# A change to a kernel

A Trainium2 kernel in raw Bass. Each change is traced through the code before it is run; then its result is given, and at the end why.

## The inputs

From the reference program:

~~~python
D_MODEL = 2048
BATCH = 1
SEQ = 256
DEPTH = 1
HEAD_DIM = 128
GRID_W = 64
Q_BLOCK = 128
EPS = 1e-6
A_HEADS = D_MODEL // (2 * HEAD_DIM)
A_KV_HEADS = A_HEADS // 4
A_GROUP = A_HEADS // A_KV_HEADS
A_ROPE_THETA = 10000.0
AXIAL_DIM = HEAD_DIM // 2
B_VDIM = 2 * HEAD_DIM
B_HEADS = D_MODEL // (2 * B_VDIM)
PARTIAL_ROPE_DIM = HEAD_DIM // 4
PARTIAL_ROPE_THETA = 500000.0
A_Q = A_HEADS * HEAD_DIM
A_KV = A_KV_HEADS * HEAD_DIM
B_QK = B_HEADS * 2 * HEAD_DIM
B_V = B_HEADS * B_VDIM
D_IN = A_Q + 2 * A_KV + 2 * B_QK + B_V
D_MIX = A_Q + B_V
D_FF = 5632
DEPTH_2 = 2
CTX_LEN = 256
POOL_WIDTH = D_MODEL // 4
CONV_WIDTH = D_MODEL // 4
NA_WIDTH = D_MODEL - POOL_WIDTH - CONV_WIDTH
MIX_WIDTH = POOL_WIDTH + NA_WIDTH + CONV_WIDTH
POOL_WINDOWS = (2, 4, 8, 16)
POOL_GROUP = POOL_WIDTH // len(POOL_WINDOWS)
NA_HEAD_DIM = 64
NA_HEADS = NA_WIDTH // NA_HEAD_DIM
NA_KH = 8
NA_KW = 16
ROPE_THETA = 10000.0
CONV_K = 31
NORM_EPS = 1e-6
LN_EPS = 1e-5
OFF_A_V = 0
def setup_inputs(seed=0):
    out = dict(first_inputs(seed))
    for name, value in second_inputs(seed + 1).items():
        if name != "x":
            out[name + "_2"] = value
    return out
def setup_inputs(seed=0):
    import zlib
    import numpy as np
    out = dict(_drawn_inputs(seed))
    spreads = {}
    factors = {'ffn1_norm': 5.081,
     'mix_norm': 3.025,
     'a_q_norm': 8.0,
     'a_k_norm': 8.0,
     'b_q_norm': 4.934,
     'b_k_norm': 4.578,
     'b_subln': 5.887,
     'ffn2_norm': 8.0,
     'out_norm': 2.875,
     'ctx_2': 2.794,
     'b_mod_2': 8.0,
     'norm_g_2': 8.0,
     'pool_scale_2': 4.243,
     'na_rpb_2': 24.703,
     'conv_dw_b_2': 57.762,
     'conv_ln_g_2': 42.021,
     'conv_ln_b_2': 64.0,
     'conv_pw_b_2': 60.247,
     'final_norm_g_2': 21.201}
    for name, (base, spread) in spreads.items():
        noise = np.random.default_rng([zlib.crc32(name.encode()), seed]).standard_normal(out[name].shape)
        drawn = base * np.exp(spread * noise) if base else spread * noise
        out[name] = __import__('jax').numpy.asarray(drawn.astype(out[name].dtype))
    for name, factor in factors.items():
        out[name] = (out[name] * factor).astype(out[name].dtype)
    return out
~~~

## The kernel

This version passes the check below. Parts that the changes do not touch are left out, as marked.

~~~python
from contextlib import ExitStack
import numpy as np
import concourse.bass as bass
from concourse import mybir
F32 = mybir.dt.float32
F32R = mybir.dt.float32r
ACT = mybir.ActivationFunctionType
ALU = mybir.AluOpType
AX = mybir.AxisListType.X
P = 128
D = 2048
KT = D // P
L = 256
CH = 512
DFF = 5632
FT = DFF // P
EPS = 1e-6
LN_EPS = 1e-5
HD = 128
# ... lines 20 to 23 left out
GRID = 64
# ... lines 25 to 30 left out
LOOK = 2
RING = 4
# ... lines 33 to 56 left out
def bias_rows(rpb):
    q, k = np.arange(GRID)[:, None], np.arange(GRID)[None, :]
    first = np.clip(q - 8, 0, GRID - 16)
# ... lines 60 to 66 left out
        self.pieces, self.taken, self.groups, self.fulls, self.turns = pieces, taken, groups, fulls, turns
def build(nc, a, out, xs_dram):
    ctx = ExitStack()
    with ctx:
        sem_names = """raw0 raw1 raw2 raw3 hi_made lo_made pieces_used acc_done acc_taken tp_done tg_full tg_hi
# ... lines 72 to 78 left out
        S = {n: ctx.enter_context(nc.semaphore(n)) for n in sem_names}
        base = (nc.sbuf_base + 63) // 64 * 64
        top = [base]
        def at(name, offset, shape, dt=F32):
            top[0] = max(top[0], base + offset + 4 * int(np.prod(shape[1:])))
            return nc.alloc_sbuf_tensor_at(name, shape, dt, offset=base + offset)
        K1 = 1024
# ... lines 86 to 89 left out
        Q = 96 * K1
# ... lines 91 to 114 left out
        gbc = at("gbc", Q + 99 * K1, [P, 4, P])
        lamv = at("lamv", Q + 101 * K1, [P, 4, P])
        sub_bc = at("sub_bc", Q + 103 * K1, [P, L])
        ogc = at("ogc", Q + 104 * K1, [P, CH])
# ... lines 119 to 124 stand in the diff
        qkvg = at("qkvg", Q, [P, 4, 4, 2 * CH])
        ca = at("ca", Q, [P, 5, 4, CH])
        pmat = at("pmat", Q + 40 * K1, [P, 2, 4, L])
        wpool = at("wpool", Q + 48 * K1, [P, 4, P])
        psc = at("psc", Q + 50 * K1, [P, CH])
        pdT = at("pdT", Q + 52 * K1, [P, 4, 2 * L])
        gatb = at("gatb", Q + 48 * K1, [P, 2, D])
        fgain = at("fgain", Q + 64 * K1, [P, D])
# ... lines 133 to 170 left out
        zv = keep("zv", [P, 6])
# ... lines 172 to 191 left out
        acc = [ctx.enter_context(nc.psum_tensor(f"acc{i}", [P, CH], F32)) for i in range(4)]
# ... lines 193 to 195 left out
        phases = {}
        total = [0, 0, 0, 0, 0]
        def phase(name, pieces, taken, groups, fulls=0, turns=None):
# ... lines 199 to 218 left out
        CA = ((10, 0), (11, 1), (0, 3), (1, 4), (12, 2))
        for ly in range(2):
# ... lines 221 to 231 left out
        TG = ((1, 0, 0, 0), (1, 1, 2, 1), (0, 0, 8, 0), (2, 0, 4, 1), (2, 1, 6, 0), (3, 0, 18, 1), (3, 1, 20, 0),
# ... lines 233 to 248 left out
        def o_done_at(eng, ph, n, t):
            if t == 0:
                eng.wait_ge(S["acc_done"], ph.done + n + 1)
            else:
                eng.wait_ge(S["pieces_used"], ph.pieces + O_END[n])
# ... lines 254 to 263 left out
        def spot(g):
            m, q = divmod(g, 4)
            return 2 * m + q % 2, q // 2
        def kt_of(n):
            u, half = spot(n)
            return 2 * u + half
        def gate_at(nt, c, j):
            at_ = ((0, 8), (0, 9), (1, 3), (1, 4), (1, 7), (1, 8), (2, 3), (2, 4)) if nt == 4 else \
                ((0, 8), (1, 3), (2, 3), (3, 3))
            return [at_.index((c, j))] if (c, j) in at_ else []
        def strip_of(nt, i):
# ... lines 275 to 284 stand in the diff
            return raw[:, u % RING, half * CH:(half + 1) * CH]
        def hi_piece(act, g):
            u, half = spot(g)
            if half == 0:
                act.wait_ge(S[f"raw{u % RING}"], 16 * (u // RING + 1))
            wait(act, "pieces_used", g + 1 - RING)
            act.activation(hi[:, g % RING, :], raw_piece(g), ACT.Copy).then_inc(S["hi_made"], 1)
        def lo_piece(dve, g):
            dve.wait_ge(S["hi_made"], g + 1)
            dve.tensor_tensor(lo[:, g % RING, :], raw_piece(g), hi[:, g % RING, :].bitcast(F32),
                              ALU.subtract).then_inc(S["lo_made"], 1)
        def mm3(pe, bank, act_hi, act_lo, slot, start, stop):
            pe.matmul(bank, act_hi, hi[:, slot, :], start=start, stop=False)
            pe.matmul(bank, act_lo, hi[:, slot, :], start=False, stop=False)
            return pe.matmul(bank, act_hi, lo[:, slot, :], start=False, stop=stop)
        def o_lo(kt, cols):
            return oT_lo[kt // 8][:, kt % 8, cols]
        def chunk_pieces(pe, src, nt, p0, kts, bank, free, after=None, before=None, apart=False, between=None):
            def product(j, t):
# ... lines 304 to 306 left out
                last = mm3(pe, bank[t][:], src(0, kt, t), src(1, kt, t), (p0 + j) % RING, j == 0, j == kts - 1)
                if j == kts - 1 and t < nt - 1:
                    last.then_inc(S["acc_done"], 1)
                if t == nt - 1:
                    last.then_inc(S["pieces_used"], 1)
            joint = kts - RING if apart else kts
            for j in range(joint):
                if before:
                    before(j)
                pe.wait_ge(S["lo_made"], p0 + j + 1)
# ... lines 317 to 320 left out
            for t in range(nt if apart else 0):
                for j in range(joint, kts):
                    if t == 0:
                        pe.wait_ge(S["lo_made"], p0 + j + 1)
# ... lines 325 to 329 left out
        def gate_done(eng, ph, c, half, t):
            if t == 0:
                eng.wait_ge(S["acc_done"], ph.done + 2 * c + half + 1)
            else:
                eng.wait_ge(S["pieces_used"], ph.pieces + 32 * c + 30 + 2 * half)
        def bank_done(eng, ph, nt, c, t, kts=16):
            if t < nt - 1:
                eng.wait_ge(S["acc_done"], ph.done + (nt - 1) * c + t + 1)
            else:
                eng.wait_ge(S["pieces_used"], ph.pieces + kts * (c + 1))
# ... lines 340 to 353 left out
        def pair_cols(lap, u, off, width):
            first = lap * P + (u * P + off)
            return slice(first, first + width)
        def na_laps(eng, step, nt):
            U = len(kinds_of(nt))
# ... lines 359 to 370 left out
        win2 = [wide_view(a["w_in_2"], ly) for ly in range(2)]
# ... lines 372 to 382 left out
        def _(sp):
            def unit(g, src):
                wait(sp, "lo_made", 4 * ((g - RING) // 2) + g % 2 + 3 if g >= RING else 0)
                sp.dma_start(raw[:, g % RING, :].rearrange("p (j n) -> p j n", j=2), src).then_inc(S[f"raw{g % RING}"], 16)
# ... lines 387 to 392 left out
            def load_gu(w, ph, mod, x_before={}):
                for i in range(FC):
                    for u in range(16):
                        if i == 0 and u in x_before:
                            x_load(x_before[u])
                        unit(ph.pieces // 2 + 16 * i + u, w[i, u])
                        if u in GU_MODS:
                            if (mod, i, u) == (MODS, 0, GU_MODS[0]):
                                sp.wait_ge(S["pieces_used"], ph.pieces)
                            mod_load(mod + 6 * i + GU_MODS.index(u))
            def load_down(w, ph, mod):
                for i in range(4):
                    for u in range(DK // 2):
                        unit(ph.pieces // 2 + 22 * i + u, w[i, u])
                        if 22 * i + u in D_MODS:
                            mod_load(mod + D_MODS.index(22 * i + u))
# ... lines 409 to 414 stand in the diff
                        unit(ph.pieces // 2 + 8 * (at + i) + u, w[first + i, u])
            def x_load(c):
                sp.dma_start(x1[:, :, c * CH:(c + 1) * CH], x_v[:, :, c * CH:(c + 1) * CH]).then_inc(S[f"x_in{c}"], 16)
            x_load(0)
            load_gu(gu[0], phases["g1"], 0, {2: 1, 4: 2, 6: 3})
            load_down(down[0], phases["d1"], 6 * FC)
            for k, c in enumerate(ORDER):
                load_wide(win1, phases["i1"], c, 1, False, k)
            o_unit = phases["o1"].pieces // 2
            for c, kt0, n in O_PARTS:
                for u in range(n // 2):
                    unit(o_unit, wout1[c, kt0 // 2 + u])
                    o_unit += 1
            load_gu(gu[1], phases["g2"], MODS)
            load_down(down[1], phases["d2"], MODS + 6 * FC)
# ... lines 430 to 442 stand in the diff
                last = phases[f"mx{ly}"]
                sp.wait_ge(S["pieces_used"], last.pieces)
                sp.dma_start(cpw[:], a["conv_pw_2"][ly].rearrange("(k p) n -> p k n", p=P)).then_inc(S["cf_in"], 16)
                sp.dma_start(cpb[:], row_bc(a["conv_pw_b_2"][ly:ly + 1, :], CH)).then_inc(S["cf_in"], 16)
# ... lines 447 to 452 left out
                sp.dma_start(x4[:, 0:2, :], xs_v).then_inc(S["x4r_in"], 16)
                if ly == 0:
                    sp.dma_start(x4[:, 2:4, :], ctx_v).then_inc(S["x4r_in"], 16)
                load_wide(wout2[ly], phases[f"o2{ly}"], 0, 4, True)
            sp.wait_ge(S["y1_made"], 1)
            sp.dma_start(out_v[:, 1], x4[:, 1]).then_inc(S["y_out"], 16)
        @block.scalar
        def _(act):
# ... lines 461 to 476 left out
            def square_root(nt):
                norms[0] += 1
                act.wait_ge(S["var_made"], norms[0])
                act.activation(sd[:, 0:nt], rs[:, 0:nt], ACT.Sqrt).then_inc(S["sd_made"], 1)
            def x_hi(ph, v, c):
                for f in range(2):
                    act.wait_ge(S["tp_done"], ph.groups + 2 * c + f + 1)
# ... lines 484 to 507 left out
            def z_root(a, b):
                norms[0] += 1
                act.wait_ge(S["var_made"], norms[0])
                act.activation(zs[:, a:b], zv[:, a:b], ACT.Sqrt).then_inc(S["sd_made"], 1)
            def z_hi(ph, n, streams):
                kt = kt_of(n)
                act.wait_ge(S["tg_full"], ph.fulls + later(streams) + n + 1)
                for who in streams:
                    ins = act.activation(hT[0][:, kt, who * L:(who + 1) * L], tm2[:, n % 2, who * L:(who + 1) * L],
                                         ACT.Identity, bias=mB[:, who, kt:kt + 1])
                ins.then_inc(S["tg_hi"], 1)
            def gate_up(ph, ly, extra):
                def u_hi(c, f):
                    act.wait_ge(S["tp_done"], ph.groups + 2 * c + f + 1)
                    act.activation(uT[0][:, 4 * c + 2 * f:4 * c + 2 * f + 2, :], tp[f][:].rearrange("p (k n) -> p k n", n=L),
                                   ACT.Copy).then_inc(S["tg_hi"], 1)
                for c in range(FC):
# ... lines 525 to 530 left out
                    wait(act, "tp_done", ph.groups + 2 * c)
                    for t in range(2):
                        gate_done(act, ph, c, 0, t)
                        act.activation(ub[:, t], acc[t][:], ACT.Silu, scale=rs[:, t:t + 1]).then_inc(S["gate_act"], 1)
                return u_hi
            def stream(p0, chunks, kts=16, last=False, after=None):
                for c in range(chunks):
                    for j in range(LOOK, kts + (0 if last and c == chunks - 1 else LOOK)):
                        hi_piece(act, p0 + kts * c + j)
                        if after:
                            after(c, j)
# ... lines 542 to 713 left out
            def ca0_side(c, j):
                if c:
                    return
                if j < 16:
                    z_hi(phases["n40"], j, (0, 1))
                if j in (5, 7):
                    t = (5, 7).index(j)
                    act.wait_ge(S["rs_made"], 5)
                    act.activation(x4[:, t, 3 * CH:D], cst[:, t], ACT.Copy, scale=zs[:, t:t + 1])
# ... lines 723 to 731 stand in the diff
                        for t in range(2):
# ... lines 733 to 741 stand in the diff
                nt = NT[ly]
                z_side = (ca0_side, ca1_side)[ly]
                def ca_side(c, j, ly=ly, nt=nt, z_side=z_side):
                    z_side(c, j)
                    ph = phases[f"ca{ly}"]
                    if c in (2, 4) and 5 <= j < 5 + nt:
                        act.wait_ge(S["acc_taken"], ph.taken + c * nt)
                        t = j - 5
                        if c == 2:
                            act.activation(ca[:, 1, t], ca[:, 1, t], ACT.Sigmoid).then_inc(S["sig_made"], 1)
                        else:
                            act.activation(ca[:, 4, t], ca[:, 4, t], ACT.Silu).then_inc(S["ag_made"], 1)
                    if c == 3 and j in (2, 3, 8, 9):
                        k = (2, 3, 8, 9).index(j)
                        if k == 0:
                            act.wait_ge(S["pad_made"], 2 * (ly + 1))
                        act.wait_ge(S["yt_done"], 4 * ly + k + 1)
# ... lines 759 to 766 stand in the diff
                    z_side(0, n)
                stream(phases[f"ca{ly}"].pieces, 5, after=ca_side)
                def gate_c(c, j, ly=ly, nt=nt):
                    if c == 0 and 5 <= j < 5 + nt:
                        act.wait_ge(S["acc_taken"], phases[f"ca{ly}"].taken + 5 * nt)
                        act.activation(gC[:, j - 5], ca[:, 2, j - 5], ACT.Silu).then_inc(S["gc_made"], 1)
                for k, (nm_, _, n_, _) in enumerate(SEGS[ly]):
                    stream(phases[f"s{ly}{nm_}"].pieces, n_, after=gate_c if k == 0 else None)
                U = 6 if nt == 4 else 4
# ... lines 776 to 834 left out
                def o_hi(n, ly=ly, nt=nt):
                    ph = phases[f"mx{ly}"]
                    act.wait_ge(S["tp_done"], ph.turns + n + 1)
                    act.activation(hT[0][:, kt_of(n), 0:nt * P], o_bank(nt, n), ACT.Copy).then_inc(S["tg_hi"], 1)
                def o2_side(c, j, ly=ly, nt=nt):
                    if c == 0 and j < 16:
                        o_hi(j)
                    for i in gate_at(nt, c, j - 6):
                        who, k = strip_of(nt, i)
                        act.wait_ge(S["gs_done"], 8 * ly + i + 1)
                        act.activation(gatb[:, who, k * CH:(k + 1) * CH], cg[i % 2][:], ACT.Copy).then_inc(S["gs_taken"], 1)
# ... lines 846 to 872 left out
            act.activation(x4[:, 0], x4[:, 0], ACT.Copy, scale=zs[:, 0:1]).then_inc(S["y_made"], 1)
            act.wait_ge(S["y_made"], 1)
            act.dma_start(out_v[:, 0], x4[:, 0]).then_inc(S["y_out"], 16)
            act.wait_ge(S["y_out"], 32)
        @block.vector
        def _(dve):
# ... lines 879 to 881 left out
            def group_lo(g, dst, dst_hi, src):
                dve.wait_ge(S["tg_hi"], g + 1)
                dve.tensor_tensor(dst, src, dst_hi, ALU.subtract).then_inc(S["tg_lo"], 1)
            def sum_squares(nt):
# ... lines 886 to 889 left out
                dve.tensor_scalar(rs[:, 0:nt], ss[:, 0:nt], 1.0 / D, EPS, ALU.mult, ALU.add).then_inc(S["var_made"], 1)
# ... lines 891 to 893 left out
            def x_lo(ph, v, c):
                for f in range(2):
                    dve.wait_ge(S["tg_hi"], ph.groups + 2 * c + f + 1)
# ... lines 897 to 901 left out
                    ins.then_inc(S["tg_lo"], 1)
            def modulation(ly, c):
# ... lines 904 to 910 left out
                dve.scalar_tensor_tensor(out=mA[:, c], in0=mA[:, c], scalar=1.0, in1=vec[:, (3 + ly) * KT:(4 + ly) * KT],
                                         op0=ALU.add, op1=ALU.mult).then_inc(S["mods_made"], 1)
            def z_sums(a, b, n):
                sums[0] += n
                dve.wait_ge(S["sq_made"], sums[0])
                link(dve.tensor_reduce(zv[:, a:b], ssp[:, a:b], AX, ALU.add))
            def z_reciprocal(a, b):
                norms[0] += 1
                dve.wait_ge(S["sd_made"], norms[0])
                dve.reciprocal(zs[:, a:b], zs[:, a:b]).then_inc(S["rs_made"], 1)
            def z_diag(a, n, at=0):
                dve.wait_ge(S["rs_made"], norms[0])
                dve.tensor_tensor(sdg[:, at:at + n], ident[:].unsqueeze(1).broadcast_to([P, n, P]),
                                  zs[:, a:a + n].unsqueeze(2).broadcast_to([P, n, P]), ALU.mult).then_inc(S["s_diag"], 1)
            def z_full(ph, src, n, streams):
                f0 = ph.fulls + later(streams)
                wait(dve, "tg_lo", ph.groups - ph.fulls + f0 + n - 1)
                cols = slice(streams[0] * L, (streams[-1] + 1) * L)
                dve.tensor_tensor(tm2[:, n % 2, cols], src[:, kt_of(n), cols], cg[0][:, cols], ALU.mult)\
                   .then_inc(S["tg_full"], 1)
            def z_lo(ph, n, streams):
                kt = kt_of(n)
                dve.wait_ge(S["tg_hi"], ph.groups + later(streams) + n + 1)
                for who in streams:
                    cols = slice(who * L, (who + 1) * L)
                    ins = dve.scalar_tensor_tensor(out=hT[1][:, kt, cols], in0=tm2[:, n % 2, cols],
                                                   scalar=mB[:, who, kt:kt + 1], in1=hT[0][:, kt, cols].bitcast(F32),
                                                   op0=ALU.add, op1=ALU.subtract)
                ins.then_inc(S["tg_lo"], 1)
# ... lines 940 to 970 left out
            def down_take(ph, c, t):
                bank_done(dve, ph, 2, c, t, DK)
                xv = x1[:, t, c * CH:(c + 1) * CH]
                dve.scalar_tensor_tensor(out=xv, in0=acc[2 * (c % 2) + t][:], scalar=0.5, in1=xv, op0=ALU.mult,
                                         op1=ALU.add).then_inc(S["acc_taken"], 1)
            def down_proj(ph, ly, after, apart=False):
                for c in range(4):
                    for j in range(LOOK, DK + (0 if apart and c == 3 else LOOK)):
                        lo_piece(dve, ph.pieces + DK * c + j)
                        m, odd = divmod(DK * c + j - 3, 2)
                        if not odd and m in D_MODS:
                            mod_part(MODS * ly + 6 * FC + D_MODS.index(m))
# ... lines 983 to 990 stand in the diff
                            extra(c, j - LOOK)
                        if after:
                            after(c, j)
                    for t in range(nt):
                        bank_done(dve, ph, nt, c, t)
                        evac(c, t)
# ... lines 997 to 1000 left out
            dve.tensor_copy(vec[:], acc[0][:, 0:NV]).then_inc(S["cols_taken"], 1)
            for j in range(LOOK):
                lo_piece(dve, j)
# ... lines 1004 to 1062 left out
            def swapped(pos, t):
                nh, k, x = 4 if pos else 2, int(pos in (0, 3, 5)), qk_src(pos, t)
                for hf in range(2):
                    if pos < 3:
                        xv, rv = (v.rearrange("p (h b s n) -> p h b s n", b=2, s=2, n=32) for v in (x, rp2[:, 0:nh * HD]))
# ... lines 1068 to 1070 left out
                    else:
                        d0, d1 = 16 * hf, 16 * (1 - hf)
                        xv, rv = x.rearrange("p (h n) -> p h n", n=HD), rp2[:, 0:nh * 32].rearrange("p (h n) -> p h n", n=32)
# ... lines 1074 to 1076 left out
            def rotated(pos, t):
                nh, k, x = 4 if pos else 2, int(pos in (0, 3, 5)), qk_src(pos, t)
                xv = x.rearrange("p (h n) -> p h n", n=HD)
# ... lines 1080 to 1088 left out
            def k_scaled(pos, t):
                nh, c0 = (2, 0) if pos == 0 else (4, 4 * pos - 2)
                xv = qk_src(pos, t).rearrange("p (h n) -> p h n", n=HD)
# ... lines 1092 to 1214 left out
            def x_add(c, t):
                xv = x1[:, t, c * CH:(c + 1) * CH]
                dve.tensor_tensor(xv, acc[2 * (c % 2) + t][:], xv, ALU.add).then_inc(S["acc_taken"], 1)
# ... lines 1218 to 1240 left out
            def d2_side(c, j):
# ... lines 1242 to 1250 left out
                if c == 3 and j == 32:
                    z_sums(4, 6, 4)
                    dve.tensor_scalar(zv[:, 4:6], zv[:, 4:6], 1.0 / D, EPS, ALU.mult, ALU.add).then_inc(S["var_made"], 1)
# ... lines 1254 to 1260 left out
            def last_product(t):
                wait(dve, "acc_taken", phases["n40"].taken - 1 + t)
                dve.tensor_tensor(cst[:, t], x1[:, t, 3 * CH:D], ogc[:], ALU.mult).then_inc(S["w_made"], 1)
# ... lines 1264 to 1268 left out
            dve.scalar_tensor_tensor(out=zv[:, 2:4], in0=zv[:, 0:2], scalar=EPS, in1=zv[:, 2:4], op0=ALU.mult,
                                     op1=ALU.add).then_inc(S["var_made"], 1)
# ... lines 1271 to 1275 left out
            def z_first(ph, src, streams):
                z_full(ph, src, 0, streams)
                z_full(ph, src, 1, streams)
                z_lo(ph, 0, streams)
            def z_next(ph, src, j, streams):
                if j < 16:
                    z_full(ph, src, j, streams)
                if j <= 16:
                    z_lo(ph, j - 1, streams)
            z_first(phases["n40"], zst, (0, 1))
            def ca0_side(c, j):
                if c == 0:
                    if j == 9:
# ... lines 1289 to 1305 stand in the diff
                    z_full(ph, zst2, n, (1,))
                for n in ctx_kts(c, j, 1):
                    z_lo(ph, n, (1,))
# ... lines 1309 to 1318 stand in the diff
                    if c == 2 and 8 <= j < 8 + nt:
                        t = j - 8
                        dve.wait_ge(S["sig_made"], 4 * ly + t + 1)
                        dve.tensor_tensor(ca[:, 0, t], ca[:, 0, t], ca[:, 1, t], ALU.mult).then_inc(S["glu_made"], 1)
                    if c == 3 and j in (4, 5, 6, 7):
# ... lines 1324 to 1338 stand in the diff
                    def tap(i, s, c0=c0):
                        j = i + c0
                        dve.wait_ge(S["conv_step"], j * 16 + (132 * ly + s + 1))
                        c, kk = s % 4, s // 4
                        yv = yT[:, c, 0:ns_, bass.ds(j * 4 + kk, L)]
                        av = cv[:, c, 0:nt * P].rearrange("p (s n) -> p s n", n=L)
                        dve.scalar_tensor_tensor(out=av, in0=yv, scalar=dw[:, ly, bass.ds(j * 16 + s, 1)], in1=av,
                                                 op0=ALU.mult, op1=ALU.add).then_inc(S["conv_step"], 1)
                    def take4(i, t, c0=c0):
                        dve.tensor_copy(qkvg[:, c0 // 2, t, bass.ds(i * CH, CH)], acc[t][:]).then_inc(S["acc_taken"], 1)
                    stream(phases[f"s{ly}{nm_}"], n_, snt, take4, extra=tap)
# ... lines 1350 to 1355 left out
                dve.tensor_scalar(sv[:, 0:nt], mv[:, 0:nt, 1], LN_EPS, None, ALU.add).then_inc(S["z_made"], 1)
                dve.wait_ge(S["cf_sd"], ly + 1)
                link(dve.reciprocal(sv[:, 0:nt], sv[:, 0:nt]))
                U = 6 if nt == 4 else 4
# ... lines 1360 to 1363 left out
                def rope(p, r):
                    xv = qkvg[:, 0:2, 0:2, p * P:(p + 1) * P]
                    cv_, sn = (ropn[:, i].unsqueeze(1).broadcast_to([P, 2, 2, P]) for i in range(2))
                    if r == 0:
                        wait(dve, "st_dve", 8 * ly + p)
                        dve.tensor_tensor(rot[:, 0], xv, cv_, ALU.mult).then_inc(S["rot_made"], 1)
# ... lines 1370 to 1377 left out
                    else:
                        dve.wait_ge(S["rot_made"], 3 * (8 * ly + p + 1))
                        dve.wait_ge(S["cg_done"], cg0 + 2 * p)
                        dve.tensor_tensor(st[:, 0:4].rearrange("p (s t) n -> p s t n", s=2), rot[:, 0], rot[:, 1],
                                          ALU.add).then_inc(S["st_dve"], 1)
# ... lines 1383 to 1388 left out
                def na_max(lap, u):
                    dve.wait_ge(S["s_done"], lap * U + (16 + u0 + u + 1))
                    if kinds[u % U][1] < 2:
# ... lines 1392 to 1395 left out
                        first = (2 * (lap + u // U) + e) * 6 * GRID + (2 - 2 * t) * GRID
# ... lines 1397 to 1468 left out
                def o_low(n, ly=ly, nt=nt):
                    dve.wait_ge(S["tg_hi"], phases[f"mx{ly}"].groups + n + 1)
                    cols = slice(0, nt * P)
                    dve.tensor_tensor(hT[1][:, kt_of(n), cols], o_bank(nt, n), hT[0][:, kt_of(n), cols].bitcast(F32),
                                      ALU.subtract).then_inc(S["tg_lo"], 1)
                for n in range(LOOK):
                    o_low(n)
                def add_gated(i, t, ly=ly, nt=nt):
# ... lines 1477 to 1482 left out
                    dve.tensor_tensor(tm2[:, t % 2], acc[t][:], gatb[:, t // 2, cols], ALU.mult)\
                       .then_inc(S["tmp_made"], 1)
                    v = (16 if ly else 0) + t + 1 + nt * i
                    dve.wait_ge(S["tmp_made"], v)
                    xv = x4[:, t, cols]
                    dve.tensor_tensor(xv, tm2[:, t % 2], xv, ALU.add).then_inc(S["acc_taken"], 1)
                def o2_side(c, j, ly=ly, nt=nt):
# ... lines 1490 to 1500 left out
                    if ly == 0:
                        if c == 0 and j in (6, 9):
                            modulation(1, (6, 9).index(j))
                        if c == 3 and j == 15:
                            for t in range(2):
                                bank_done(dve, phases["o20"], 4, 3, t)
                                add_gated(3, t)
                            z_sums(0, 2, 14)
                            dve.tensor_scalar(zv[:, 0:2], zv[:, 0:2], 1.0 / D, EPS, ALU.mult, ALU.add)\
                               .then_inc(S["var_made"], 1)
                            z_reciprocal(0, 2)
                            z_diag(0, 2)
                            bank_done(dve, phases["o20"], 4, 3, 2)
                            add_gated(3, 2)
                    elif c and j in (9, 10):
# ... lines 1516 to 1527 stand in the diff
                w_tile(x4, fgain[:, 3 * CH:D], t, 3)
            z_sums(0, 2, 0)
            dve.tensor_scalar(zv[:, 0:2], zv[:, 0:2], 1.0 / D, EPS, ALU.mult, ALU.add).then_inc(S["var_made"], 1)
            z_reciprocal(0, 2)
            dve.wait_ge(S["rs_made"], norms[0])
            dve.wait_ge(S["w_made"], 16)
            dve.tensor_scalar(x4[:, 1], x4[:, 1], zs[:, 1:2], None, ALU.mult).then_inc(S["y1_made"], 1)
        @block.tensor
        def _(pe):
            def fill(bank, n):
                for _ in range(n):
                    pe.matmul(bank[:, 0:2 * P], ones[:], dw[:].rearrange("p a n -> p (a n)"), start=True, stop=True)
# ... lines 1540 to 1553 left out
            def begin(ph):
                pe.wait_ge(S["tg_lo"], ph.groups)
                wait(pe, "acc_taken", ph.taken)
            def x_turn(ph, c, ready=None):
                if ready:
                    ready()
                for f in range(2):
                    wait(pe, "tg_lo", ph.groups + 2 * c + f - 1 if c else ph.groups)
# ... lines 1562 to 1566 left out
            def h_ready(nph, kt):
                pe.wait_ge(S["tg_lo"], nph.groups + kt // 2 + 1)
            def gate_up(ph, nph, gates, turn):
                def u_turn(c):
                    pe.wait_ge(S["acc_taken"], ph.taken + 2 * c + 2)
                    pe.wait_ge(S["cols_taken"], 7)
                    for f in range(2):
                        pe.wait_ge(S["tg_lo"], ph.groups + 2 * c + f - 1)
# ... lines 1575 to 1579 left out
                for c in range(FC):
                    p0 = ph.pieces + 32 * c
                    for j in range(32):
                        kt, half = spot(j)
                        pe.wait_ge(S["lo_made"], p0 + j + 1)
                        if c == 0 and half == 0:
                            h_ready(nph, kt)
                        for t in range(2):
# ... lines 1588 to 1593 left out
                            last = mm3(pe, acc[2 * half + t][:], h1[0][:, kt, t * P:(t + 1) * P],
                                       h1[1][:, kt, t * P:(t + 1) * P], (p0 + j) % RING, kt == 0, kt == KT - 1)
                            if kt == KT - 1 and t == 0:
                                last.then_inc(S["acc_done"], 1)
                        last.then_inc(S["pieces_used"], 1)
# ... lines 1599 to 1603 left out
            def down_proj(ph, gates, u_turn, after, apart=False):
                def last_rows(j):
                    pe.wait_ge(S["tg_lo"], ph.groups - (2 if kt_of(j) < FT - 4 else 0))
# ... lines 1607 to 1619 left out
            def stream(ph, src, chunks, nt, before):
                for c in range(chunks):
                    chunk_pieces(pe, src, nt, ph.pieces + 16 * c, 16, acc,
                                 lambda t, c=c: wait(pe, "acc_taken", ph.taken + nt * (c - 1) + t + 1 if c else
                                                     ph.taken + min(t + 1 - before, 0)))
# ... lines 1625 to 1636 left out
            def hT_tile(h, kt, t):
                return hT[h][:, kt, t * P:(t + 1) * P]
# ... lines 1639 to 1641 left out
            pe.transpose(acc[0][:, 0:NV], vrow[:], ident[0:NV, 0:NV]).then_inc(S["cols_made"], 1)
# ... lines 1643 to 1647 left out
            def rows_turn():
                pe.wait_ge(S["tg_lo"], phases["n1"].groups + 7)
# ... lines 1650 to 1667 left out
            def heads_turn(g):
                pos, half, _, bank = TG[g]
# ... lines 1670 to 1692 left out
            def turn_p(k, pv):
                pe.wait_ge(S["pn_made"], k + 1)
                if k == 0:
                    pe.wait_ge(S["tg_lo"], g0)
# ... lines 1697 to 1721 left out
            def diff_turn(h):
# ... lines 1723 to 1725 left out
                else:
                    pe.wait_ge(S["tg_lo"], g0 + h - 1)
# ... lines 1728 to 1753 left out
            for c, kt0, n in O_PARTS:
                if kt0 == 0 and c == 1:
                    pe.wait_ge(S["oh_lo"], A_HEADS)
                elif kt0 in (8, 12):
                    pe.wait_ge(S["tg_lo"], g0 + (2 if kt0 == 8 else 4))
                for k in range(n):
                    kt = kt0 + kt_of(k)
                    pe.wait_ge(S["lo_made"], ph.pieces + i + 1)
                    for t in range(2):
# ... lines 1763 to 1765 left out
                        last = mm3(pe, acc[2 * (c % 2) + t][:], oT_hi[:, kt, tt], o_lo(kt, tt), (ph.pieces + i) % RING,
                                   kt == 0, kt == KT - 1)
                        if kt == KT - 1 and t == 0:
                            last.then_inc(S["acc_done"], 1)
                    last.then_inc(S["pieces_used"], 1)
# ... lines 1771 to 1790 left out
            z_turn(cst, 0, 0)
            fill(cg[1], 2)
            rows_over(1, 0, 2)
            fill(cg[1], 4)
            def ca1_side(c, j):
# ... lines 1796 to 1807 stand in the diff
            for ly in range(2):
                nt = NT[ly]
                def ca_side(c, j, ly=ly, nt=nt):
                    if ly:
                        ca1_side(c, j)
                    if (c, j) == (2, 13) or (c, j) == (3, 3):
                        c0 = 0 if c == 2 else 2
                        pe.wait_ge(S["glu_made"], 4 * ly + nt)
                        wait(pe, "zt_taken", z_turned[0])
                        if c0:
                            pe.wait_ge(S["yt_taken"], 4 * ly + 2)
                        for k in range(c0, c0 + 2):
# ... lines 1820 to 1827 stand in the diff
                            pe.wait_ge(S["tg_lo"], phases[f"ca{ly}"].groups)
                        if g >= 2:
                            pe.wait_ge(S["pl_taken"], 4 * ly + g - 1)
                        for s in range(nt // 2):
                            for i in range(2):
# ... lines 1833 to 1840 stand in the diff
                            pe.wait_ge(S["py_taken"], 4 * ly + t - 1)
                        for g in range(4):
                            ins = pe.matmul(cg[t % 2][:, g * P:(g + 1) * P], pdT[:, g, t * P:(t + 1) * P], wpool[:, g, :],
                                            start=True, stop=True)
                        ins.then_inc(S["py_done"], 1)
                z_stream(phases[f"ca{ly}"], phases[f"n4{ly}"], nt, ca_side)
                pe.wait_ge(S["tg_lo"], phases[f"ca{ly}"].groups)
                before = nt
                for nm_, _, n_, snt in SEGS[ly]:
                    stream(phases[f"s{ly}{nm_}"], hT_tile, n_, snt, before=before)
# ... lines 1851 to 1876 left out
                U = 6 if nt == 4 else 4
# ... lines 1878 to 1954 left out
                def o_turn(n, ly=ly, nt=nt, ring=ring, units=units):
                    ph, kt = phases[f"mx{ly}"], kt_of(n)
                    if n >= ring:
                        pe.wait_ge(S["tg_lo"], ph.groups + n - ring + 1)
# ... lines 1959 to 2071 left out
~~~

## The check

Each version is built for the chip and then run in the instruction-level simulator with its race detector on. The run must end, and the outputs must be finite and agree with the reference within bounds. A version can fail by a data race, a semaphore race, a deadlock, NaN or inf, wrong values, a read of memory that it has not written, or a refusal by the build. The simulator fills memory that was never written with NaN and refuses most reads of bytes that still belong to an earlier tile. The race detector takes semaphore waits and drains, with what follows from them, as order. Queue order serves between TensorE's matmuls and transposes, except in the row-tile case below; on another engine it does not order a compute instruction's write after an earlier compute instruction's read, whatever the distance. It also counts as data races, when nothing orders them, two engines on one PSUM bank and 32-partition quadrant, reads included; two matmuls from different row tiles of one tiling mode into one bank and quadrant; and two Pool instructions in which different Q7 cores both read or both write the same 16 partitions, the cores being counted from each operand's start partition. A wait on an engine's compute instruction covers its earlier compute instructions. Most reads of SBUF or PSUM bytes last written under another tensor's name are refused, padding included.

## Change 1, to the kernel above

~~~diff
--- before.py
+++ after.py
@@ -119,6 +119,7 @@
         hT = [at("hT_hi", H, [P, KT, 2 * L], F32R), at("hT_lo", H + 32 * K1, [P, KT, 2 * L], F32R)]
         x4 = at("x4", Q, [P, 4, D])
         tm2 = at("tm2", Q + 32 * K1, [P, 2, CH])
+        tm3 = at("tm3", Q + 40 * K1, [P, CH])
         sdg = at("sdg", Q + 100 * K1, [P, 4, P])
         zst2 = at("zst2", Q + 64 * K1, [P, KT, 2 * L])
         sqj2 = at("sqj2", Q + 36 * K1, [P, 2, CH])
@@ -275,10 +276,18 @@
             return (i % 2, i // 2) if nt == 4 else (0, i)
         def o_bank(nt, n):
             return tp[n % 2][:] if nt == 4 else (tp[0], tp[1], acc[2], acc[3])[n % 4][:, 0:L]
+        def shared(p):
+            m, r = divmod(p, 4)
+            return m % 2, 4 * (m // 2) + r
+        def x_kt(p):
+            return p if p < 4 else p // 2 + 2 if p % 2 == 0 and p <= 26 else None
+        def pool_places(ly):
+            return (((3, 6), (3, 7), (3, 10), (3, 11)), ((3, 11), (3, 12), (3, 15), (3, 16))) if ly == 0 else \
+                (((3, 13), (3, 14), (4, 1), (4, 2)), ((4, 2), (4, 3), (4, 6), (4, 7)))
         def later(streams):
             return 16 if streams == (1,) else 0
         def ctx_kts(c, j, behind=0):
-            n, r = divmod(16 * (c - 1) + j - LOOK, 2)
+            n, r = divmod(16 * c + j - 30, 2)
             return [n] if r == behind and 0 <= n < 16 else []
         def raw_piece(g):
             u, half = spot(g)
@@ -409,6 +418,10 @@
             def ahead(w, ph, first):
                 for u in range(RING):
                     unit(ph.pieces // 2 + u, w[first, u])
+            def both_chunks(w, ph, m0, m1):
+                for m in range(m0, m1):
+                    for i in range(2):
+                        unit(ph.pieces // 2 + 2 * m + i, w[CA[m % 2][0], m // 2 * 2 + i])
             def load_wide(w, ph, first, n, begun=False, at=0):
                 for i in range(n):
                     for u in range(RING if begun and i == 0 else 0, 8):
@@ -430,13 +443,19 @@
             for ly in range(2):
                 nt = NT[ly]
                 ph = phases[f"ca{ly}"]
-                ahead(win2[ly], ph, CA[0][0])
+                if ly == 0:
+                    ahead(win2[ly], ph, CA[0][0])
+                else:
+                    both_chunks(win2[ly], ph, 0, 2)
                 wait(sp, "acc_taken", phases[f"ca{ly}"].taken)
                 sp.dma_start(pmat[:], a["pmat"]).then_inc(S["ca_const_in"], 16)
                 sp.dma_start(wpool[:], a["w_pool_2"][ly].rearrange("g c d -> c g d")).then_inc(S["ca_const_in"], 16)
                 sp.dma_start(psc[:], row_bc(a["pool_scale_2"][ly], CH)).then_inc(S["ca_const_in"], 16)
+                if ly:
+                    both_chunks(win2[ly], ph, 2, 8)
                 for k, (c, _) in enumerate(CA):
-                    load_wide(win2[ly], ph, c, 1, k == 0, k)
+                    if ly == 0 or k >= 2:
+                        load_wide(win2[ly], ph, c, 1, k == 0, k)
                 for nm_, c0, n_, _ in SEGS[ly]:
                     load_wide(win2[ly], phases[f"s{ly}{nm_}"], c0 + 2, n_)
                 ahead(wout2[ly], phases[f"o2{ly}"], 0)
@@ -723,9 +742,10 @@
                     act.activation(x4[:, t, 0:3 * CH], x1[:, t, 0:3 * CH], ACT.Copy, scale=zs[:, t:t + 1])\
                        .then_inc(S["x4_in"], 1)
             def ca1_side(c, j):
+                n = x_kt(16 * c + j)
+                if n is not None:
+                    z_hi(phases["n41"], n, (0,))
                 if c == 0:
-                    if j < 16:
-                        z_hi(phases["n41"], j, (0,))
                     if j == 10:
                         act.wait_ge(S["acc_taken"], phases["ca1"].taken)
                         z_take(zst2, 1, 1, 3)
@@ -733,9 +753,8 @@
                             square(sqj2[:, t], x4[:, 2 + t, 3 * CH:D], ssp[:, 2 + t, 3:4])
                     if j == 15:
                         z_root(2, 4)
-                else:
-                    for n in ctx_kts(c, j):
-                        z_hi(phases["n41"], n, (1,))
+                for n in ctx_kts(c, j):
+                    z_hi(phases["n41"], n, (1,))
             units = 0
             cgs = 12
             for ly in range(2):
@@ -759,8 +778,8 @@
                         act.activation(yT[:, k, 0:nt // 2, PAD:PAD + L],
                                        tp[k % 2][:, 0:nt * P].rearrange("p (s n) -> p s n", n=L),
                                        ACT.Copy).then_inc(S["yt_taken"], 1)
-                    if c == 3 and j in (11, 12, 15, 16):
-                        g = (11, 12, 15, 16).index(j)
+                    if (c, j) in pool_places(ly)[1]:
+                        g = pool_places(ly)[1].index((c, j))
                         act.wait_ge(S["pl_done"], 4 * ly + g + 1)
                         act.activation(pdT[:, g, 0:nt * P], cg[g % 2][:, 0:nt * P], ACT.Copy).then_inc(S["pl_taken"], 1)
                 for n in range(LOOK):
@@ -983,8 +1002,22 @@
                         after(c, j)
                     for t in range(1 if apart and c == 3 else 0, 2):
                         down_take(ph, c, t)
-            def stream(ph, chunks, nt, evac, last=False, extra=None, after=None):
-                for c in range(chunks):
+            def both_chunks(ph, take, after):
+                for p in range(LOOK, 32 + LOOK):
+                    lo_piece(dve, ph.pieces + p)
+                    c = 0 if p < 16 + LOOK else 1
+                    after(c, p - 16 * c)
+                    if p == 30:
+                        dve.wait_ge(S["acc_done"], ph.done + 1)
+                        take(0, 0)
+                        dve.wait_ge(S["pieces_used"], ph.pieces + 28)
+                        take(0, 1)
+                dve.wait_ge(S["acc_done"], ph.done + 2)
+                take(1, 0, 2)
+                dve.wait_ge(S["pieces_used"], ph.pieces + 32)
+                take(1, 1, 2)
+            def stream(ph, chunks, nt, evac, last=False, extra=None, after=None, first=0):
+                for c in range(first, chunks):
                     for j in range(LOOK, 16 + (0 if last and c == chunks - 1 else LOOK)):
                         lo_piece(dve, ph.pieces + 16 * c + j)
                         if extra:
@@ -1289,17 +1322,26 @@
                         dve.wait_ge(S["x4_in"], 2)
                     z_next(phases["n40"], zst, j, (0, 1))
             def ca1_side(c, j):
-                ph = phases["n41"]
-                if c == 0:
-                    z_next(ph, zst2, j, (0,))
-                    if j == 13:
-                        z_sums(2, 4, 2)
-                        dve.tensor_scalar(zv[:, 2:4], zv[:, 2:4], 1.0 / D, EPS, ALU.mult, ALU.add)\
-                           .then_inc(S["var_made"], 1)
-                    if j == 16:
-                        z_reciprocal(2, 4)
-                        z_diag(2, 2)
-                    return
+                ph, p = phases["n41"], 16 * c + j
+                n, m = x_kt(p), x_kt(p - 1)
+                if n is not None:
+                    z_full(ph, zst2, n, (0,))
+                if m is not None:
+                    z_lo(ph, m, (0,))
+                if p == 4:
+                    bank_done(dve, phases["o20"], 4, 3, 3)
+                    dve.tensor_tensor(tm3[:], acc[3][:], gatb[:, 1, 3 * CH:D], ALU.mult).then_inc(S["tmp_made"], 1)
+                    dve.wait_ge(S["tmp_made"], 16)
+                    xv = x4[:, 3, 3 * CH:D]
+                    dve.tensor_tensor(xv, tm3[:], xv, ALU.add).then_inc(S["acc_taken"], 1)
+                if p == 13:
+                    z_sums(2, 4, 2)
+                    dve.tensor_scalar(zv[:, 2:4], zv[:, 2:4], 1.0 / D, EPS, ALU.mult, ALU.add)\
+                       .then_inc(S["var_made"], 1)
+                if p == 16:
+                    z_reciprocal(2, 4)
+                if p == 27:
+                    z_diag(2, 2)
                 for n in ctx_kts(c, j):
                     if n == 0:
                         dve.wait_ge(S["sbc_done"], 4)
@@ -1309,10 +1351,10 @@
             units = 0
             for ly in range(2):
                 nt = NT[ly]
-                def ca_take(i, t, ly=ly):
+                def ca_take(i, t, bank=0, ly=ly):
                     if i == 0 and t == 0:
                         dve.wait_ge(S["xs_out"], 16 * (ly + 1))
-                    dve.tensor_copy(ca[:, CA[i][1], t], acc[t][:]).then_inc(S["acc_taken"], 1)
+                    dve.tensor_copy(ca[:, CA[i][1], t], acc[bank + t][:]).then_inc(S["acc_taken"], 1)
                 z_side = (ca0_side, ca1_side)[ly]
                 def ca_side(c, j, ly=ly, nt=nt, z_side=z_side):
                     z_side(c, j)
@@ -1324,15 +1366,17 @@
                         k = 4 * ly + j - 4
                         dve.tensor_scalar(cv[:, j - 4], ones[:, 0:1].broadcast_to([P, 2 * L]), cvec[:, k:k + 1], None,
                                           ALU.mult).then_inc(S["conv_step"], 1)
-                    if c == 4 and j in (9, 10, 14, 15)[:nt]:
-                        t = (9, 10, 14, 15).index(j)
+                    if c == 4 and j in ((9, 10, 14, 15) if ly == 0 else (14, 15)):
+                        t = ((9, 10, 14, 15) if ly == 0 else (14, 15)).index(j)
                         if t == 0:
                             dve.wait_ge(S["ca_const_in"], 48 * (ly + 1))
                         dve.wait_ge(S["py_done"], 4 * ly + t + 1)
                         dve.wait_ge(S["ag_made"], 4 * ly + t + 1)
                         link(dve.tensor_tensor(ya[:, t], cg[t % 2][:], psc[:], ALU.mult))
                         dve.tensor_tensor(ya[:, t], ya[:, t], ca[:, 4, t], ALU.mult).then_inc(S["py_taken"], 1)
-                stream(phases[f"ca{ly}"], 5, nt, ca_take, after=ca_side)
+                if ly:
+                    both_chunks(phases["ca1"], ca_take, ca_side)
+                stream(phases[f"ca{ly}"], 5, nt, ca_take, after=ca_side, first=2 if ly else 0)
                 dve.wait_ge(S["yt_taken"], 4 * ly + 4)
                 ns_ = nt // 2
                 for nm_, c0, n_, snt in SEGS[ly]:
@@ -1516,12 +1560,12 @@
                         dve.wait_ge(S["fin_in"], 16)
                         w_tile(x4, fgain[:, (c - 1) * CH:c * CH], j - 9, c - 1)
                 def add_but_last(i, t):
-                    if ly or i < 3 or t == 3:
+                    if ly or i < 3:
                         add_gated(i, t)
                 stream(phases[f"o2{ly}"], 4, nt, add_but_last, last=ly == 1, after=o2_side)
                 if ly:
                     break
-                dve.wait_ge(S["acc_taken"], phases["ca1"].taken)
+                dve.wait_ge(S["acc_taken"], phases["ca1"].taken - 1)
                 dve.wait_ge(S["sbc_done"], 3)
                 z_first(phases["n41"], zst2, (0,))
             for t in range(2):
@@ -1796,12 +1840,28 @@
                 if (c, j) == (0, 8):
                     pe.wait_ge(S["acc_taken"], phases["ca1"].taken)
                     z_turn(x4, 2, 3 * CH)
-                if (c, j) == (1, 0):
+                if (c, j) == (1, 12):
                     rows_over(3, L, 2)
             def z_stream(ph, nph, nt, after):
-                for c in range(5):
+                for p in range(32 if nt == 2 else 0):
+                    c, j = shared(p)
+                    kt = kt_of(j)
+                    if c == 0:
+                        pe.wait_ge(S["tg_lo"], nph.groups + j + 1)
+                    pe.wait_ge(S["lo_made"], ph.pieces + p + 1)
+                    for t in range(2):
+                        if j == 0:
+                            pe.wait_ge(S["acc_taken"], ph.taken - 4 + 2 * c + t + 1)
+                        last = mm3(pe, acc[2 * c + t][:], hT_tile(0, kt, t), hT_tile(1, kt, t), (ph.pieces + p) % RING,
+                                   j == 0, j == KT - 1)
+                        if j == KT - 1 and t == 0:
+                            last.then_inc(S["acc_done"], 1)
+                    last.then_inc(S["pieces_used"], 1)
+                    after(*divmod(p, 16))
+                for c in range(2 if nt == 2 else 0, 5):
                     def free(t, c=c):
-                        pe.wait_ge(S["acc_taken"], ph.taken - 4 + t + 1 if c == 0 else ph.taken + nt * (c - 1) + t + 1)
+                        pe.wait_ge(S["acc_taken"], ph.taken - 4 + t + 1 if c == 0 else ph.taken + t + 1 if nt == 2 and c == 2
+                                   else ph.taken + nt * (c - 1) + t + 1)
                     chunk_pieces(pe, hT_tile, nt, ph.pieces + 16 * c, 16, acc, free, lambda j, c=c: after(c, j),
                                  (lambda j: pe.wait_ge(S["tg_lo"], nph.groups + j + 1)) if c == 0 else None)
             units, cgs = 0, 12
@@ -1820,8 +1880,8 @@
                             for t in range(nt):
                                 ins = pe.transpose(tp[k % 2][:, t * P:(t + 1) * P], ca[:, 0, t, k * P:(k + 1) * P], ident[:])
                             ins.then_inc(S["yt_done"], 1)
-                    if c == 3 and j in (6, 7, 10, 11):
-                        g = (6, 7, 10, 11).index(j)
+                    if (c, j) in pool_places(ly)[0]:
+                        g = pool_places(ly)[0].index((c, j))
                         if g == 0:
                             pe.wait_ge(S["ca_const_in"], 48 * (ly + 1))
                             pe.wait_ge(S["acc_taken"], phases[f"ca{ly}"].taken + 3 * nt)
@@ -1833,8 +1893,8 @@
                                 ins = pe.matmul(cg[g % 2][:, s * L:(s + 1) * L], ca[:, 3, 2 * s + i, g * P:(g + 1) * P],
                                                 pmat[:, i, g, :], start=(i == 0), stop=(i == 1))
                         ins.then_inc(S["pl_done"], 1)
-                    if c == 4 and j in (4, 5, 10, 11)[:nt]:
-                        t = (4, 5, 10, 11).index(j)
+                    if c == 4 and j in ((4, 5, 10, 11) if ly == 0 else (9, 10)):
+                        t = ((4, 5, 10, 11) if ly == 0 else (9, 10)).index(j)
                         if t == 0:
                             pe.wait_ge(S["pl_taken"], 4 * ly + 4)
                         if t >= 2:
~~~

### Trace

1. Hunks, in order.
   - New `tm3` at Q+40K, 2 KiB.
   - Helpers `shared`, `x_kt`, `pool_places`; `ctx_kts` moves from 16c+j-18 to 16c+j-30.
   - SP: `both_chunks` loads units for two interleaved chunks, and `load_wide` is skipped for k<2 in layer 1.
   - ACT: `ca1_side` z_hi schedule, pool copies moved.
   - DVE: `both_chunks`, `stream(first=)`, `ca1_side` with the deferred add through `tm3`, `ca_take(bank)`, py places, `add_but_last`, the wait `taken - 1`.
   - PE: `rows_over` at (1,12), the shared loop over acc[0..3], `free` for c==2, pool and py places.

2. Do the loaded weights match the pieces used? `shared`: p=0..3 is chunk 0, j 0..3; p=4..7 is chunk 1, j 0..3; p=16..19 is chunk 0, j 8..11; p=28..31 is chunk 1, j 12..15. SP puts `w[CA[m % 2][0], m // 2 * 2 + i]` in unit 2m+i. For m=6 that is chunk 0, units 6 and 7, which are kt 12..15; `kt_of(12..15)` gives 12, 14, 13, 15. These agree. `load_wide` with k=2 starts at unit 16, piece 32. No unit is skipped or loaded twice.

3. Does SP's wait on `acc_taken` ca1.taken starve the deferred add? SP issues units 0..3 (pieces 0..7) first. DVE reaches p==4 after `lo_piece(4)`, which needs hi piece 4, which needs `pieces_used` +1, PE's p=0. PE p=0 waits for tg_lo groups+1 (from `z_first`) and acc_taken taken-3 and taken-2, both met by `o2_side` (3,15). The add is reached. PE p=4 waits taken-1 for acc[2] and taken for acc[3], the latter supplied by DVE p=4. No cycle is visible.

4. z for stream 0. `x_kt`: 0, 1, 2, 3 at p=0..3, then 4 at p=4, 5 at 6, 15 at 26, then None. `z_first` does full 0 and 1 and lo 0. DVE p=2 does full 2 and lo 1; p=4 does full 4 and lo 3; p=27 does lo 15. PE needs lo 3 at p=3; DVE p=4 needs only PE p=0. PE p=11 needs lo 7, made at DVE p=11, which needs PE p=7. PE p=27 needs lo 15 at DVE p=27, which needs PE p=23. ACT calls z_hi at the same p after making the hi piece, so DVE p can proceed to its full. It closes without a cycle.

5. The deferred add. Semaphore value: i=3, t=3, nt=4 gives tmp_made 16, as written. `bank_done(dve, phases["o20"], 4, 3, 3)` waits o20 pieces+64, so acc[3] is complete. `tm3` is written and read under its own name, with the wait between. It is fp32 SBUF and legal for VectorE; acc[3] is the only PSUM input. The gate strip is the one that `add_gated(3, 2)` already read.

6. `tm3` covers Q+40..42K, under `pmat` (Q+40..48K). SP loads `pmat` only after acc_taken reaches ca1.taken, which the add itself raises, so the read of `tm3` precedes the DMA. wpool and psc over gatb close by that same wait. ca0's pool reads of `pmat` by PE precede o20's pieces, for which DVE has waited. tm2: z_first's write follows `taken - 1`, covering the read by add (3,2).

7. Evacuation. Chunk 0 ends at p=27: `acc_done` +1 and pieces_used +28 are right. DVE takes at p=30. Chunk 1 ends at p=31: +2 and +32. Takes count +1..+4. PE chunk 2 waits taken+t+1, chunk 3 taken+5 and +6. Chunk 2's `bank_done` is done+3. ACT's sigmoid at (2,5) waits +4. All agree. The added `first=2` resumes lo pieces at 34, after `both_chunks` ended at 33.

8. Norm of the ctx stream. DVE p=4 raises taken; PE (0,8) turns x4, ACT (0,10) squares it, DVE p=13 sums, ACT (0,15) takes the root, DVE p=16 takes the reciprocal, p=27 makes the diagonal. PE's `rows_over` follows p=28. Could it write cg[0] while stream 0's z_full still reads the bank? PE p=27 waited tg_lo groups+16, so lo 15 and full 15 are over. DVE's n=0 at p=30 waits `sbc_done` 4, so PE's write precedes the read.

9. Ctx z runs from index 30 to 60, (3,12), with lo at (3,13). Pool g=0 writes cg[0] at PE (3,13), after tg_lo ca1.groups. DVE (3,13) needs only PE (3,9). tm2 lies under ca[:,4,0:2], written by take 3. The check does not let queue order put a VectorE write after an earlier VectorE read, so an order is needed: tg_lo to PE (3,13), then acc_done at (3,15), then the take. That chain closes it.

10. Pool copies. PE g=2 at (4,1), index 65, waits ACT's g=0 copy at (4,2), index 66, which needs PE index 62. PE g=3 at 66 waits ACT 67, which needs PE 63. ACT copies g=2 and g=3 at 70 and 71; PE py at (4,9) waits for four. DVE reads at (4,14) and (4,15), within j up to 17. Layer 0's places equal the old ones.

11. Does the later reading of `zst2` (Q+64..96K, until index 60 instead of 48) meet another writer? ACT writes `yT` from (3,2), DVE writes `cv` at (3,4..7), and `pad_made` gates ACT at (3,2). The offsets of yT and cv and the code that raises pad_made are left out. An unordered overlap, or a pad that waits for the ctx stream's end, would fail; neither can be shown. The issuer of the xs store behind `xs_out` is also left out.

12. Take (0,0) at p=30 writes ca[:,0], over x4[:,0], after the xs_out wait. ca[:,3] over x4[:,3] is written after chunk 2, long after PE (0,8) and ACT (0,10) read it. After py at (4,15), later lo pieces and PE's waits on them order the next overwrites of ca[:,4].

13. Every printed count and wait closes. The riskiest new access is `tm3` under `pmat`, closed by SP's `wait(sp, "acc_taken", phases[f"ca{ly}"].taken)`. The remaining doubt is the hidden placement beside zst2. The forecast is a pass.

Verdict before the run: it passes the check (chance of passing: 60 in 100).

### Result

The version passed the check.

## Why change 1 passed

A near version deadlocked:

~~~text
DeadlockException: Deadlock detected!
simulate(): machine quiescent with 57 timeline(s) still parked — deadlock:
  core 0 I-15001: parked on SemWait { wait: SyncWait { sync_type: semaphore, id: 104, ant_name: Some("hi_made"), wait_mode: sem_ge_imm, wait_value: Some(1596), wait_reg: None }, receive_overhead_ns: 7 }
  core 0 I-2164: parked on SemWait { wait: SyncWait { sync_type: semaphore, id: 105, ant_name: Some("lo_made"), wait_mode: sem_ge_imm, wait_value: Some(1596), wait_reg: None }, receive_overhead_ns: 0 }
[cut]
~~~

From that version to this one (the hunks that bear on the fault; 4 others are left out):

~~~diff
--- before.py
+++ after.py
@@ -282,8 +282,11 @@
         def x_kt(p):
             return p if p < 4 else p // 2 + 2 if p % 2 == 0 and p <= 26 else None
+        def pool_places(ly):
+            return (((3, 6), (3, 7), (3, 10), (3, 11)), ((3, 11), (3, 12), (3, 15), (3, 16))) if ly == 0 else \
+                (((3, 13), (3, 14), (4, 1), (4, 2)), ((4, 2), (4, 3), (4, 6), (4, 7)))
         def later(streams):
             return 16 if streams == (1,) else 0
         def ctx_kts(c, j, behind=0):
-            n, r = divmod(16 * (c - 2) + j - LOOK, 2)
+            n, r = divmod(16 * c + j - 30, 2)
             return [n] if r == behind and 0 <= n < 16 else []
         def raw_piece(g):
@@ -776,6 +779,6 @@
                                        tp[k % 2][:, 0:nt * P].rearrange("p (s n) -> p s n", n=L),
                                        ACT.Copy).then_inc(S["yt_taken"], 1)
-                    if c == 3 and j in (11, 12, 15, 16):
-                        g = (11, 12, 15, 16).index(j)
+                    if (c, j) in pool_places(ly)[1]:
+                        g = pool_places(ly)[1].index((c, j))
                         act.wait_ge(S["pl_done"], 4 * ly + g + 1)
                         act.activation(pdT[:, g, 0:nt * P], cg[g % 2][:, 0:nt * P], ACT.Copy).then_inc(S["pl_taken"], 1)
@@ -1878,6 +1881,6 @@
                                 ins = pe.transpose(tp[k % 2][:, t * P:(t + 1) * P], ca[:, 0, t, k * P:(k + 1) * P], ident[:])
                             ins.then_inc(S["yt_done"], 1)
-                    if c == 3 and j in (6, 7, 10, 11):
-                        g = (6, 7, 10, 11).index(j)
+                    if (c, j) in pool_places(ly)[0]:
+                        g = pool_places(ly)[0].index((c, j))
                         if g == 0:
                             pe.wait_ge(S["ca_const_in"], 48 * (ly + 1))
~~~

The deciding place is the pool turn's g == 0 wait in layer 1, `pe.wait_ge(S["tg_lo"], phases[f"ca{ly}"].groups)`, which needs the low part of all 16 ctx strips. `ctx_kts` with `16 * c + j - 30` puts the last `z_lo` at index 61, (3, 13). `pool_places` puts the wait after product 61. DVE's index 61 needs hi piece 61, and so `pieces_used` +58, which PE has passed.

In the near version the wait stood at (3, 6), after product 54, while `16 * (c - 2) + j - LOOK` put the last `z_lo` at index 65. With PE stopped, `pieces_used` stays at +55. `wait(act, "pieces_used", g + 1 - RING)` then allows hi pieces only to index 58, so DVE parks on index 59. Counting 1536 pieces before `ca1` (partly inferred from omitted tables), that is `hi_made` 1596, the printed value. The `lo_made` 1596 is likely SP's `unit` wait, whose thresholds fit it; the message names neither engine nor PE's wait.

The rule comes from the code: a wait in PE's stream may need only work that the four-piece ring lets ACT and DVE reach. Moving only `ctx_kts` would still leave index 61 out of reach of (3, 6) (not run).

On a chip. No chip run of this version is shown, and a pass in the simulator leaves that open.

The trace in hindsight. The forecast was right. Step 9 decided it: the last ctx low part at (3,13), "DVE (3,13) needs only PE (3,9)", which recounts as `pieces_used` +58. Step 10 closes the moved pool turns the same way: PE index 65 needs ACT index 66, which needs product 62. Step 13 ranked `tm3` as the riskiest access, while the near version broke at the wait of step 9. Step 11 rested on left-out lines, the offsets of `yT` and `cv`, the `pad_made` code and the issuer of the `xs_out` store; the pass settles these for the simulator. The trace named no second fault.

To carry over. When work fed by a small piece ring is delayed or spread out, compare the index of its last item with the index of every PE wait on the full count: that item must lie no further ahead than the ring lets the other engines run.
